# A change to a kernel

A Trainium2 kernel in Tile. Each change is traced through the code before it is run; then its result is given, and at the end why.

## The inputs

From the reference program:

~~~python
D_MODEL = 1024
BATCH = 1
SEQ = 512
DEPTH = 1
MIX_WIDTH = D_MODEL // 2
N_BRANCH = 4
EPS = 1e-6
RWKV_HEAD_DIM = 64
RWKV_HEADS = MIX_WIDTH // RWKV_HEAD_DIM
RWKV_DECAY_LORA = 64
RWKV_A_LORA = 64
RWKV_G_LORA = 128
RWKV_DECAY_SCALE = 0.6065306597
RWKV_GN_EPS = 64e-5
GLA_HEADS = 4
GLA_DK = MIX_WIDTH // 2
GLA_DV = MIX_WIDTH
GLA_GATE_LORA = 16
GLA_TAU = 16.0
GLA_CHUNK = 16
MLSTM_HEADS = 4
MLSTM_DQK = MIX_WIDTH // 2
MLSTM_DV = MIX_WIDTH
MLSTM_CONV = 4
MLSTM_CHUNK = 64
SSD_HEADS = 8
SSD_HEAD_DIM = MIX_WIDTH // SSD_HEADS
SSD_GROUPS = 2
SSD_HPG = SSD_HEADS // SSD_GROUPS
SSD_STATE = 128
SSD_CONV = 4
SSD_CHUNK = 128
SSD_CONV_DIM = MIX_WIDTH + 2 * SSD_GROUPS * SSD_STATE
D_FF = 2816
FFN_CONV = 3
RWKV_IN = 3 * MIX_WIDTH + RWKV_DECAY_LORA + RWKV_A_LORA + RWKV_G_LORA
GLA_IN = 2 * GLA_DK + 2 * GLA_DV + GLA_GATE_LORA
MLSTM_IN = 2 * MLSTM_DQK + 2 * MLSTM_DV + 2 * MLSTM_HEADS
SSD_IN = MIX_WIDTH + SSD_CONV_DIM + SSD_HEADS
GATE_IN = N_BRANCH * D_MODEL
~~~

The reference program's inputs, by name, type and shape:

~~~text
x: float32 [1, 512, 1024]
mix_norm_g: float32 [1, 1024]
w_in: float32 [1, 1024, 10528]
rwkv_mu: float32 [1, 1792]
rwkv_w0: float32 [1, 512]
rwkv_w_up: float32 [1, 64, 512]
rwkv_a0: float32 [1, 512]
rwkv_a_up: float32 [1, 64, 512]
rwkv_g_up: float32 [1, 128, 512]
rwkv_k_k: float32 [1, 512]
rwkv_k_a: float32 [1, 512]
rwkv_r_k: float32 [1, 8, 64]
rwkv_gn_g: float32 [1, 512]
rwkv_gn_b: float32 [1, 512]
gla_f_up: float32 [1, 16, 256]
gla_f_bias: float32 [1, 256]
gla_norm_g: float32 [1, 128]
mlstm_conv_w: float32 [1, 4, 512]
mlstm_conv_b: float32 [1, 512]
mlstm_i_bias: float32 [1, 4]
mlstm_f_bias: float32 [1, 4]
mlstm_norm_g: float32 [1, 512]
ssd_conv_w: float32 [1, 4, 1024]
ssd_conv_b: float32 [1, 1024]
ssd_dt_bias: float32 [1, 8]
ssd_a_log: float32 [1, 8]
ssd_d: float32 [1, 8]
ssd_norm_g: float32 [1, 512]
branch_proj: float32 [1, 4, 512, 1024]
w_out: float32 [1, 1024, 1024]
ffn_norm_g: float32 [1, 1024]
ffn_up: float32 [1, 1024, 5632]
ffn_conv_w: float32 [1, 3, 5632]
ffn_conv_b: float32 [1, 5632]
ffn_down: float32 [1, 2816, 1024]
final_norm_g: float32 [1024]
~~~

## The kernel

This version passes the check below. Parts that the changes do not touch are left out, as marked.

~~~python
from contextlib import ExitStack, nullcontext
import numpy as np
import concourse.bass as bass
import concourse.tile as tile
from concourse import mybir
from concourse._compat import with_exitstack
F32 = mybir.dt.float32
F32R = mybir.dt.float32r
AF = mybir.ActivationFunctionType
ALU = mybir.AluOpType
PSUM = bass.MemoryType.PSUM
DRAM = bass.MemoryType.DRAM
P = 128
T = 512
D = 1024
KD = D // P
MIX = 512
D_FF = 2816
NF = D_FF // P
EPS = 1e-6
GN_EPS = 64e-5
DECAY = 0.6065306597
FA, FB, FC, FD, FG = 0, 1792, 3344, 4888, 6432
HD = 64
C = 64
NCH = T // C
NB = T // P
TAPS = {}
NRAW = 3
Q = dict(
    P_lo=0, P_p0=200, P_small=400, P_gv=400, P_gqk=1, P_x=200, P_go=30, P_br1=60, P_z=60, P_p1=60, P_br3=600, P_m=60, P_ga0=0, P_br0=30, P_ga2=30, P_br2=600, split=800, NA=8, NA2=7, L_x=1, L_go=1, L_br1=0, L_g=0, L_p1=1, L_br3=2, L_m=1, E_kn=0, E_kp=0, E_ak=3, E_b1=0, E_b2=1, E_k1=0, E_k2=0, E_at=0, E_lw=3, E_bl=3, E_bm=1, E_U=0, E_go=0, E_xd=0, E_ah=1, E_dd=0, E_e1=2, C_uv=0, C_zm=0, C_y2=1, C_ga=0, C_yt=0, C_gv=1, C_kt=0, C_u=0, C_go=0, C_mv=1, C_xt=1, C_bt=1, C_sn=0, C_wo=0, WM=5, WO=1, ZP=0, YT2=0,
)
DOM = dict(WM=[2, 3, 4, 5, 6, 7], WO=[0, 1, 2, 3], ZP=[0, 1, 2], E_kn=[0], E_go=[0], E_U=[0])
PARTS = None
NW, NWC, NWG, NWS, NWM, NTH = 11, 2, 14, 16, 13, 2
def _head_cols(base, hf, j):
    heads = (4 * hf + j, 4 * hf + 2 + j)
    return np.concatenate([base + h * HD + np.arange(HD) for h in heads])
def _perm():
    return np.concatenate([_head_cols(0, hf, j) for hf in range(2) for j in range(2)])
# ... lines 41 to 44 left out
    for hf in range(2):
# ... lines 46 to 65 left out
FM = _fm_order()
FM_NAMES = list(FM)
FM_AT = {n: i for i, n in enumerate(FM_NAMES)}
TM_COLS = {"gv": FB + 512, "sz": FD, "mv": FC + 512}
TM_AT = {n: 4 * i for i, n in enumerate(TM_COLS)}
_PF = [("mu", 14), ("w0", 4), ("a0", 4), ("kk", 4), ("ka", 4), ("rk", 4), ("gng", 4), ("gnb", 4),
# ... lines 72 to 77 left out
NPF = _n
def _consts():
    s = np.arange(P)[:, None]
    t = np.arange(P)[None, :]
    ident = (s == t).astype(np.float32)
    causal = (s <= t).astype(np.float32)
    bd32 = causal * (s // 32 == t // 32)
    s6, t6 = np.arange(P)[:, None] % 64, np.arange(64)[None, :]
    inc, st = (s6 <= t6).astype(np.float32), (s6 < t6).astype(np.float32)
    maskz = np.concatenate([inc, st, st, inc], axis=1)
    i2 = (s6 == t6).astype(np.float32)
    lo, hi, no = np.arange(P) < 64, np.arange(P) >= 64, np.zeros(P, bool)
    ob = np.stack([lo, hi, no, no, no, no, lo, hi], axis=1).astype(np.float32)
    return np.ascontiguousarray(np.concatenate([ident, causal, bd32, maskz, i2, ob], axis=1, dtype=np.float32))
_CW = [("ident", 128), ("causal", 128), ("bd32", 128), ("maskz", 256), ("i2", 64), ("ob", 8)]
C_AT, _n = {}, 0
for _name, _k in _CW:
    C_AT[_name] = (_n, _n + _k)
    _n += _k
NC_ = _n
# ... lines 98 to 112 left out
    pm = _perm()
# ... lines 114 to 138 left out
def kernel_body(ctx: ExitStack, tc: tile.TileContext, A, out):
    nc = tc.nc
    V, S, G, PE = nc.vector, nc.scalar, nc.gpsimd, nc.tensor
    def EN(k, j=0):
        return G if (Q["E_" + k] >> j) & 1 else V
    def CP(k):
        return V.tensor_copy if Q["C_" + k] else S.copy
    def hp_(k):
        return tc.high_priority(Q["P_" + k]) if Q["P_" + k] else nullcontext()
    def on(p):
        return PARTS is None or p in PARTS
    def tap(name, ap):
        if name in TAPS:
            nc.sync.dma_start(TAPS[name], ap)
    cp = ctx.enter_context(tc.tile_pool(name="cp", bufs=1))
    rpad = ctx.enter_context(tc.tile_pool(name="rpad", bufs=1, side="right"))
    rpad.tile([P, 56], F32, name="rpad")
    wp = ctx.enter_context(tc.tile_pool(name="wp", bufs=1))
    ps_ctx = ExitStack()
    psd = ps_ctx.enter_context(tc.tile_pool(name="psd", bufs=3, space=PSUM))
    psr = ps_ctx.enter_context(tc.tile_pool(name="psr", bufs=3, space=PSUM))
    psm = ps_ctx.enter_context(tc.tile_pool(name="psm", bufs=2, space=PSUM))
    dense = [psd]
    dr = ctx.enter_context(tc.tile_pool(name="dr", bufs=1, space=DRAM))
    def pd():
        return dense[0].tile([P, T], F32, tag="d", name="psd")
    wide, turn = [False], [0]
    def pm():
        turn[0] += 1
        if wide[0] and turn[0] % Q["WM"] > Q["WO"]:
            return pr_()
        return psm.tile([P, T], F32, tag="m", name="psm")
    def pr_():
        return psr.tile([P, T], F32, tag="r", name="psr")
    cst = cp.tile([P, NC_], F32, name="cst")
    pf = cp.tile([P, NPF], F32, name="pf")
    K = {n: cst[:, a:b] for n, (a, b) in C_AT.items()}
    ident = K["ident"]
    def col(name, i=0, lo=0, hi=P):
        return pf[lo:hi, PF_AT[name] + i:PF_AT[name] + i + 1]
    def w_tiles():
        return (wp.tile([P, 512], F32R, tag="hi", name="hi", bufs=3), wp.tile([P, 512], F32R, tag="lo", name="lo", bufs=3))
    def split_h(src, h, tiles=None, eng=V):
        raw = wp.tile([P, 512], F32, tag="raw", name="raw", bufs=NRAW)
        nc.sync.dma_start(raw, src[:, 512 * h:512 * h + 512])
        hi, lo = tiles or w_tiles()
        with tc.high_priority(Q["split"]):
            S.copy(hi, raw)
            eng.tensor_tensor(lo, raw, hi.bitcast(F32), op=ALU.subtract)
        return hi, lo
    pl = [0]
    def split_w(src, tiles=(None, None), eng=V):
        return [split_h(src, h, tiles[h], G if (pl[0] >> h) & 1 else eng) for h in range(2)]
    def mm3(ps, lh, ll, rh, rl, first, last):
        PE.matmul(ps, lh, rh, start=first, stop=False)
        PE.matmul(ps, lh, rl, start=False, stop=False)
        PE.matmul(ps, ll, rh, start=False, stop=last)
    x_v = A["x"].rearrange("(b p) d -> p b d", p=P)
    mhalf = cp.tile([P, 32], F32, name="mhalf")
    V.memset(mhalf, -0.5)
    one = cp.tile([P, 1], F32, name="one")
    V.memset(one, 1.0)
    def rpow(dst, src, scale, eps):
        w = src.shape[-1]
        V.tensor_scalar(dst, src, scalar1=scale, scalar2=eps, op0=ALU.mult, op1=ALU.add)
        return G.tensor_tensor(dst, dst, mhalf[0:dst.shape[0], 0:w], op=ALU.pow)
    def split_fm(hi, lo, ps):
        S.copy(hi, ps)
        V.tensor_tensor(lo, ps, hi.bitcast(F32), op=ALU.subtract)
    warm = cp.tile([P, 1], F32, name="warm")
    S.activation(warm, one, AF.Square)
    uh = cp.tile([P, KD, T], F32R, name="uh")
    ul = cp.tile([P, KD, T], F32R, name="ul")
    def norm_T(xt, gb, b, pool, dh, dl, nb_=1, banks=None):
        sq = pool.tile([P, D], F32, tag="sq", name="sq", bufs=nb_)
        ss = pool.tile([P, 1], F32, tag="ss", name="ss", bufs=2)
        S.activation(sq, xt, AF.Square, accum_out=ss)
        r = rpow(ss, ss, 1.0 / D, EPS)
        un = pool.tile([P, D], F32, tag="un", name="un", bufs=nb_)
        V.scalar_tensor_tensor(un, xt, ss, gb, op0=ALU.mult, op1=ALU.mult)
        for q in range(2):
            ps = (banks or [pm])[(2 * b + q) % len(banks or [pm])]()
            for k in range(4):
                PE.transpose(ps[:, k * P:(k + 1) * P], un[:, (4 * q + k) * P:(4 * q + k + 1) * P], ident)
            pv = ps.rearrange("p (k t) -> p k t", k=4)
            split_fm(dh[:, 4 * q:4 * q + 4, b * P:(b + 1) * P], dl[:, 4 * q:4 * q + 4, b * P:(b + 1) * P], pv)
        return r
    def fm_halves(jobs, eng=V):
        ws = [split_w(src, tiles, eng) for src, tiles in jobs]
        pss = [pd() for _ in jobs]
        for h in range(2):
            ts = slice(256 * h, 256 * h + 256)
            for w, ps in zip(ws, pss):
                for k in range(KD):
                    hi, lo = w[k // 4]
                    ks = slice((k % 4) * P, (k % 4 + 1) * P)
                    mm3(ps[:, ts], hi[:, ks], lo[:, ks], uh[:, k, ts], ul[:, k, ts], k == 0, k == KD - 1)
        return pss
    p0 = ExitStack()
    np_ = p0.enter_context(tc.tile_pool(name="np", bufs=1, side="right", reuse_waits="tile"))
    xt = np_.tile([P, NB, D], F32, name="xt")
    g1 = np_.tile([P, D], F32, name="g1")
# ... lines 241 to 243 left out
    for b in range(1, NB):
        nc.sync.dma_start(xt[:, b], x_v[:, b])
    for b in range(NB):
        norm_done = norm_T(xt[:, b], g1, b, np_, uh, ul, 2, [pr_, pd, pr_, pm])
    pair = lambda: (np_.tile([P, 512], F32R, tag="wh", name="wh", bufs=4), np_.tile([P, 512], F32R, tag="wl", name="wl", bufs=4))
# ... lines 249 to 254 left out
    mp = ctx.enter_context(tc.tile_pool(name="mp", bufs=1))
    def fm(name):
        w = split_w(A["wfm"][FM_AT[name]])
        ps = pd()
        for k in range(KD):
            hi, lo = w[k // 4]
            ks = slice((k % 4) * P, (k % 4 + 1) * P)
            mm3(ps, hi[:, ks], lo[:, ks], uh[:, k], ul[:, k], k == 0, k == KD - 1)
        return ps
# ... lines 264 to 283 left out
    def t2(pool=None):
        pl, n = pool or wpool
        return pl.tile([P, T], F32, tag="w", name="w", bufs=n)
    def resets(n):
        m = t2()
        G.memset(m, 1.0)
        G.memset(m[:, 0:T:n], 0.0)
        return m
    mp.tile([P, 16], F32, name="mpad")
    dskip = mp.tile([P, 8], F32, name="dskip")
    nc.sync.dma_start(dskip, A["gvec"][3 * D:3 * D + 8].partition_broadcast(P))
    V.tensor_scalar(dskip, dskip, scalar1=0.5, scalar2=None, op0=ALU.mult)
    omu = mp.tile([P, 14], F32, name="omu")
    V.tensor_scalar(omu, pf[:, PF_AT["mu"]:PF_AT["mu"] + 14], scalar1=-1.0, scalar2=1.0, op0=ALU.mult, op1=ALU.add)
    hwa = mp.tile([P, 8], F32, name="hwa")
    V.tensor_scalar(hwa, pf[:, PF_AT["w0"]:PF_AT["w0"] + 8], scalar1=0.5, scalar2=None, op0=ALU.mult)
    oka = mp.tile([P, 4], F32, name="oka")
    V.tensor_scalar(oka, pf[:, PF_AT["ka"]:PF_AT["ka"] + 4], scalar1=-1.0, scalar2=1.0, op0=ALU.mult, op1=ALU.add)
    hng = mp.tile([P, 5], F32, name="hng")
# ... lines 303 to 305 left out
    def ob():
        return mp.tile([P, T], F32, tag="ob", name="ob", bufs=4)
    def out_tiles(i):
        oh = br.tile([P, 4, T], F32R, tag="oh", name=f"oh{i}", bufs=1)
        ol = br.tile([P, 4, T], F32R, tag="ol", name=f"ol{i}", bufs=1)
        return oh, ol
    def emit_out(name, os_):
        oh, ol = out_tiles(name)
        for j in range(4):
            S.copy(oh[:, j], os_[j])
            G.tensor_tensor(ol[:, j], os_[j], oh[:, j].bitcast(F32), op=ALU.subtract)
        tap(name + "oh", oh.bitcast(F32))
        tap(name + "ol", ol.bitcast(F32))
        return oh, ol
    def gate(i, j):
        pg = fm(f"gt{i * 8 + j}")
        th = br.tile([P, T], F32, tag="th", name="th", bufs=NTH)
        S.activation(th, pg, AF.Tanh, scale=0.5)
        return th
    def gates_ahead(i, js):
        gd = dr.tile([KD, P, T], F32, name=f"gd{i}")
        for j in js:
            nc.sync.dma_start(gd[j], gate(i, j))
        return gd, js
    def branch(i, oh, ol, kind, mh=None, ml=None, ahead=(None, ()), js=range(KD)):
        w = None
        for j in js:
            if j % 2 == 0:
                w = split_w(A["bp"][i * 4 + j // 2])
            if j in ahead[1]:
                th = br.tile([P, T], F32, tag="th", name="th", bufs=NTH)
# ... lines 337 to 344 left out
            if kind == "first":
                merged[j] = br.tile([P, T], F32, tag="mg", name=f"mg{j}", bufs=KD)
# ... lines 347 to 355 left out
    def shift(ps, mi):
        y = t2()
        S.activation(y, ps, AF.Identity, scale=omu[:, mi:mi + 1])
        V.scalar_tensor_tensor(y[:, 1:T], ps[:, 0:T - 1], col("mu", mi), y[:, 1:T], op0=ALU.mult, op1=ALU.add)
        return y
    rs64, W = [None], {}
    def rwkv_lo():
        rs64[0] = rpp.tile([P, T], F32, tag="pp", name="rs64", bufs=3)
        G.memset(rs64[0], 1.0)
        G.memset(rs64[0][:, 0:T:C], 0.0)
        W["wau"] = rpp.tile([P, 512], F32, tag="pp", name="wau", bufs=3)
        nc.sync.dma_start(W["wau"], A["wau"])
        W["gup"] = rpp.tile([P, 512], F32, name="gup")
        nc.sync.dma_start(W["gup"], A["gup"])
        W["rkb"] = rpp.tile([P, 4, HD], F32, name="rkb")
        V.tensor_copy(W["rkb"], pf[:, PF_AT["rk"]:PF_AT["rk"] + 4].unsqueeze(2).to_broadcast([P, 4, HD]))
        wa = rpp.tile([P, T], F32, tag="pp", name="wa", bufs=3)
        ps = ps_lo[0]
        S.activation(wa, ps, AF.Identity, scale=omu[:, 0:1])
        V.scalar_tensor_tensor(wa[:, 1:T], ps[:, 0:T - 1], col("mu", 0), wa[:, 1:T], op0=ALU.mult, op1=ALU.add)
        S.activation(wa[0:64], wa[0:64], AF.Tanh)
        sg = rpp.tile([P, T], F32, name="sg")
        ps = ps_lo[1]
        S.activation(sg, ps, AF.Identity, scale=omu[:, 1:2])
        V.scalar_tensor_tensor(sg[:, 1:T], ps[:, 0:T - 1], col("mu", 1), sg[:, 1:T], op0=ALU.mult, op1=ALU.add)
        S.activation(sg, sg, AF.Tanh, scale=0.5)
        V.tensor_scalar(sg, sg, scalar1=0.5, scalar2=0.5, op0=ALU.mult, op1=ALU.add)
        return wa, sg
    def rwkv_proj(hf):
# ... lines 385 to 393 left out
        nq = dr.tile([P, 16], F32, name=f"nq{hf}")
        nc.sync.dma_start(nq.rearrange("(r q) t -> r (q t)", r=4), sq[0:4])
        nn = mp.tile([P, 16], F32, tag="nn", name="nn", bufs=1)
        nc.sync.dma_start(nn, nq)
        V.tensor_scalar(nn, nn, scalar1=1e-24, scalar2=None, op0=ALU.max)
        G.tensor_tensor(nn, nn, mhalf[:, 0:16], op=ALU.pow)
        nd = dr.tile([2, 2, T], F32, name=f"nd{hf}")
# ... lines 401 to 405 left out
        rs = [shift(fm(f"r{hf}{j}"), m0 + 2 + j) for j in range(2)]
# ... lines 407 to 414 left out
    def rwkv_half(hf, wa, sg, os_, ks, rs, vs, nb):
        m0 = 2 + 6 * hf
        jt = lambda j: 2 * hf + j
        UV = [None] * NCH
        for pr in range(NCH // 2):
            psv = pr_()
            for j in range(2):
                PE.transpose(psv[:, j * P:(j + 1) * P], vs[j][:, pr * P:(pr + 1) * P], ident)
            for par in range(2):
                c = 2 * pr + par
                UV[c] = rp.tile([P, 4, HD], F32, tag="uv", name=f"uv{hf}{c}", bufs=8)
                rr = slice(64 * par, 64 * par + 64)
                CP("uv")(UV[c][rr].rearrange("p a b -> p (a b)"), psv[rr, 0:256])
        bks, krs, rks = [], [], []
        Dk = rp.tile([P, 2, NCH], F32, tag="Dk", name="Dk", bufs=2)
        for j in range(2):
# ... lines 431 to 447 left out
            EN("at", j).tensor_scalar(at, at, scalar1=0.5, scalar2=0.5, op0=ALU.mult, op1=ALU.add)
            kn = nb[j]
            EN("kn", j).scalar_tensor_tensor(kn, ks[j], col("kk", jj), nb[j], op0=ALU.mult, op1=ALU.mult)
# ... lines 451 to 455 left out
            bk = rp.tile([P, NCH, P], F32, tag="b4", name="bk", bufs=3)
            bk4 = bk.rearrange("p (a b) (h c) -> p a (b h) c", a=4, h=2)
            v4 = lambda t_: t_.rearrange("p (a b c) -> p a b c", a=4, b=2)
            EN("b1", j).tensor_tensor(bk4[:, :, 0:4:3, :], v4(kp), v4(E2), op=ALU.mult)
            EN("b2", j).tensor_tensor(bk4[:, :, 1:3, :], v4(at), v4(E2), op=ALU.mult)
            kr = rp.tile([P, NCH, 3, C], F32, tag="kr", name="kr", bufs=2)
            v3 = lambda t_: t_.rearrange("p (a c) -> p a c", c=C)
            EN("k1", j).tensor_tensor(kr[:, :, 1], v3(rs[j]), v3(E3), op=ALU.mult)
            for h2 in range(2):
                rr = slice(64 * h2, 64 * h2 + 64)
                sl, il = (2, 0) if h2 == 0 else (0, 2)
                EN("k2", j).tensor_tensor(kr[rr, :, sl, 1:C], v3(kn)[rr, :, 1:C], v3(E3)[rr, :, 0:C - 1], op=ALU.mult)
                G.tensor_copy(kr[rr, :, sl, 0:1], v3(kn)[rr, :, 0:1])
                with tc.issue_after(norm_done.ins):
                    G.tensor_copy(kr[rr, :, il], K["i2"][rr].unsqueeze(1).to_broadcast([64, NCH, C]))
            G.tensor_tensor(kp, kp, rs[j], op=ALU.mult)
            bks.append(bk)
            krs.append(kr)
            rks.append(kp)
        bvs = []
        psb = [pr_(), pr_()]
# ... lines 477 to 479 left out
        for h2 in range(2):
# ... lines 481 to 483 left out
        lr = dr.tile([64, 32, 64], F32, name=f"lr{hf}")
        zms, GA = [], [None] * NCH
        for pr in range(NCH // 2):
            zm = rp.tile([P, 2, 2, 384], F32, tag="zm", name=f"zm{hf}{pr}", bufs=4)
            z4 = [pr_().rearrange("p (u t) -> p u t", u=4) for _ in range(2)]
            for par in range(2):
                for j in range(2):
                    c = 2 * pr + par
                    for m in range(2):
                        mr = slice(64 * m, 64 * m + 64)
                        for h2 in range(2):
                            rr = slice(64 * h2, 64 * h2 + 64)
                            rhs = krs[j][rr, c, 1 - h2:3 - h2, :]
                            PE.matmul(z4[h2][mr, 2 * par + j], bks[j][rr, c, mr], rhs.rearrange("p a b -> p (a b)"), start=True, stop=True)
            for h2 in range(2):
                zo = 64 + 128 * h2
                V.tensor_tensor(zm.rearrange("p q j t -> p (q j) t")[:, :, zo:zo + 128], z4[h2],
                                K["maskz"][:, 128 * h2:128 * h2 + 128].unsqueeze(1).to_broadcast([P, 4, 128]), op=ALU.mult)
            psb = pr_()
            for par in range(2):
                for j in range(2):
                    q = 2 * par + j
                    PE.transpose(psb[:, q * P:(q + 1) * P], bks[j][:, 2 * pr + par, :], ident)
            CP("zm")(zm.rearrange("p q j (s t) -> p (q j) s t", s=6)[:, :, 0:6:5, :], psb.rearrange("p (q s t) -> p q s t", q=4, s=2))
            for par in range(2):
                c = 2 * pr + par
                a = 64 if par == 0 else 0
                cs = 4 * (par * 4 + pr)
                nc.sync.dma_start(lr[:, cs:cs + 4, :].rearrange("s (j x) t -> s j (x t)", j=2), zm[a:a + 64, par, :, 128:256])
            zms.append(zm)
        Ls = rp.tile([P, 32, 32], F32, tag="b4", name="Ls", bufs=3)
        for i in range(2):
            nc.sync.dma_start(Ls[32 * i:32 * i + 32], lr[32 * i:32 * i + 32, :, 32 * i:32 * i + 32].rearrange("s u t -> u s t"))
        M = rp.tile([P, 32, 32], F32, tag="b4", name="Mi", bufs=3)
        Ls, M = Ls[0:64], M[0:64]
        Mf = M.rearrange("p a b -> p (a b)")
        tmpf = rp.tile([P, 256], F32, tag="xs", name="Mt", bufs=1)[0:64]
# ... lines 521 to 529 left out
        mnd = dr.tile([64, 32, 32], F32, name=f"mnd{hf}")
        mtd = dr.tile([64, 32, 32], F32, name=f"mtd{hf}")
        nc.sync.dma_start(mnd, M)
        nc.sync.dma_start(mtd, Ls)
        MT = rp.tile([P, 16, 64], F32, tag="MT", name="MT", bufs=1)
        MN = rp.tile([P, T], F32, tag="wc", name="MN", bufs=NWC).rearrange("p (u t) -> p u t", u=16)
        G.memset(MT, 0.0)
        for par in range(2):
            a = 64 if par == 0 else 0
            for i in range(2):
                u0 = i * 32 + par * 16
                nc.sync.dma_start(MT[a + 32 * i:a + 32 * i + 32, :, 32 * i:32 * i + 32], mtd[u0:u0 + 16].rearrange("u s t -> s u t"))
            nc.sync.dma_start(MN[a:a + 32], mnd[par * 16:par * 16 + 16].rearrange("u t s -> t u s"))
        ps1 = pr_()
        p1 = ps1.rearrange("p (u t) -> p u t", u=16)
        Y2 = rp.tile([P, T], F32, tag="wc", name="Y2", bufs=NWC).rearrange("p (u t) -> p u t", u=16)
        ps2 = pr_()
        p2 = ps2.rearrange("p (u t) -> p u t", u=16)
        base = (64, 0)
        for pr in range(4):
            for j in range(2):
                for h2 in range(2):
                    u = pr * 4 + j * 2 + h2
                    o = 160 + 64 * h2
                    for par, a in enumerate(base):
                        PE.matmul(p1[a + 32:a + 64, u], zms[pr][a:a + 32, par, j, o:o + 32], MN[a:a + 32, u], start=True, stop=True)
        for a in base:
            CP("y2")(Y2[a + 32:a + 64], p1[a + 32:a + 64])
        for u in range(16):
# ... lines 559 to 562 left out
        Yt = rp.tile([P, NCH, 2, HD], F32, tag="b4", name="Yt", bufs=3)
        def make_ga(c):
            pr, par = c // 2, c % 2
            a = 64 if par == 0 else 0
            vr = slice(64 - a, 128 - a)
            psa = pr_()
            GA[c] = rp.tile([P, 2, 2, HD], F32, tag="ga", name=f"ga{hf}{c}", bufs=2)
            for j in range(2):
                for h2 in range(2):
                    orow = slice(64 - 64 * h2, 128 - 64 * h2)
                    o = 128 + 64 * h2
                    PE.matmul(psa[orow, j * HD:(j + 1) * HD], zms[pr][vr, par, j, o:o + 64], UV[c][vr, 2 * h2 + j], start=True, stop=True)
            for h2 in range(2):
                orow = slice(64 - 64 * h2, 128 - 64 * h2)
                CP("ga")(GA[c][orow, h2].rearrange("p a b -> p (a b)"), psa[orow, 0:128])
                if c == 0:
                    G.memset(GA[c][64 * h2:64 * h2 + 64, h2], 0.0)
        make_ga(0)
        for c in range(NCH):
            pr, par = c // 2, c % 2
            a = 64 if par == 0 else 0
            ur = slice(a, a + 64)
            if c < NCH - 1:
                make_ga(c + 1)
            zm, uv, ga = zms[pr], UV[c], GA[c]
            psx = pr_()
            x4 = psx.rearrange("p (u t) -> p u t", t=HD)
            for h2 in range(2):
                for j in range(2):
                    PE.matmul(x4[ur, 2 * h2 + j], krs[j][:, c, 2 - 2 * h2], ga[:, h2, j], start=True, stop=True)
            xs = rp.tile([P, 256], F32, tag="xs", name="xs", bufs=1)
            V.tensor_scalar(xs[ur], psx[ur, 0:256], scalar1=-1.0, scalar2=None, op0=ALU.mult)
            for h2 in range(2):
                for j in range(2):
                    PE.matmul(x4[ur, 4 + 2 * h2 + j], MT[ur, pr * 4 + j * 2 + h2, :], xs[ur, (2 * h2 + j) * HD:(2 * h2 + j + 1) * HD], start=True, stop=True)
            V.tensor_copy(uv[ur].rearrange("p a b -> p (a b)"), psx[ur, 256:512])
            psy = [pr_(), pr_()]
            if c:
                for j in range(2):
                    for m in range(2):
                        for h2 in range(2):
                            rr = slice(64 * h2, 64 * h2 + 64)
                            PE.matmul(psy[h2][64 * m:64 * m + 64, j * HD:(j + 1) * HD], krs[j][rr, c, h2 + m], ga[rr, h2, j], start=(j == 0), stop=False)
            for h2 in range(2):
                rr = slice(64 * h2, 64 * h2 + 64)
                yr = slice(64 - 64 * h2, 128 - 64 * h2)
                for j in range(2):
                    lz = zm[:, par, j, 256 * h2:256 * h2 + 128]
                    PE.matmul(psy[h2][:, j * HD:(j + 1) * HD], lz, uv[:, 2 * h2 + j], start=(c == 0 and j == 0), stop=(j == 1))
                if c < NCH - 1:
                    V.tensor_tensor(GA[c + 1][rr, h2], psy[h2][rr, 0:128].rearrange("p (j v) -> p j v", j=2),
                                    Dk[rr, :, c:c + 1].to_broadcast([64, 2, HD]), op=ALU.mult)
                CP("yt")(Yt[yr, c].rearrange("p a b -> p (a b)"), psy[h2][yr, 0:128])
        tap(f"Yt{hf}", Yt)
        m1 = rp.tile([P, 16], F32, tag="gm", name="gm", bufs=1)
        Yv = Yt.rearrange("p c j v -> p (c j) v")
        V.tensor_reduce(m1, Yv, axis=mybir.AxisListType.X, op=ALU.add)
        V.tensor_scalar(m1, m1, scalar1=1.0 / HD, scalar2=None, op0=ALU.mult)
        V.tensor_tensor(Yv, Yv, m1.unsqueeze(2).to_broadcast([P, 16, HD]), op=ALU.subtract)
        sq = rp.tile([P, 16, HD], F32, tag="b4", name="gsq", bufs=3)
        S.activation(sq, Yv, AF.Square)
        v1 = rp.tile([P, 16], F32, tag="gv", name="gv", bufs=1)
        V.tensor_reduce(v1, sq, axis=mybir.AxisListType.X, op=ALU.add)
        rpow(v1, v1, 1.0 / HD, GN_EPS)
        V.tensor_tensor(Yv, Yv, v1.unsqueeze(2).to_broadcast([P, 16, HD]), op=ALU.mult)
        o2 = [mp.tile([P, T], F32, tag="oa", name="oa", bufs=2) for _ in range(2)] if hf == 0 else [ob(), ob()]
        for q in range(2):
# ... lines 630 to 633 left out
            for h2 in range(2):
                S.activation(o2[h2][:, 256 * q:256 * q + 256].rearrange("p (c t) -> p c t", c=4), pv[:, :, 1 - h2, :], AF.Identity,
                             scale=col("gng", 2 * hf + h2), bias=col("gnb", 2 * hf + h2))
        for h2 in range(2):
            jn = 2 * hf + h2
# ... lines 639 to 643 left out
    lsg = mp.tile([P, T], F32, name="lsg")
    Z = {}
    def small():
        Z["fup"] = fup = gA.tile([16, 256], F32, name="fup")
        nc.sync.dma_start(fup, A["fup"])
        Z["smt"] = smt = gA.tile([P, T], F32, name="smt")
# ... lines 650 to 655 left out
        S.activation(smt, ps, AF.Identity, bias=col("smb"))
        ab = t2()
        S.activation(ab, ps, AF.Abs, bias=col("smb"))
        S.activation(ab, ab, AF.Exp, scale=-1.0)
        S.activation(lsg, ab, AF.Ln, bias=one)
# ... lines 661 to 663 left out
    def gla():
# ... lines 665 to 677 left out
        qz = gA.tile([P, 16, 2, 32], F32, name="qz")
        for h2 in range(2):
# ... lines 680 to 684 left out
        for p in range(2):
# ... lines 686 to 698 left out
            dk = mp.tile([P, 16], F32, tag="gdk", name="gdk", bufs=2)
# ... lines 700 to 716 left out
            U = [t2() for _ in range(4)]
# ... lines 718 to 758 left out
    def gla_out(os_):
# ... lines 760 to 765 left out
        rn = mp.tile([P, 16], F32, tag="grn", name="grn", bufs=1)
# ... lines 767 to 777 left out
    def row_bcast(rn, n, name):
        pst = pm()
        PE.transpose(pst[0:4 * n, 0:P], rn, ident)
        nt = mp.tile([4 * n, P], F32, tag="nt", name="nt", bufs=1)
        V.tensor_copy(nt, pst[0:4 * n, 0:P])
        nd = dr.tile([n, T], F32, name=name)
# ... lines 784 to 790 left out
    def conv4(ps, w, b, n, i, pool=None):
        y = t2(pool)
        S.activation(y, ps, AF.Identity, scale=col(w, 3 * n + i), bias=col(b, i))
        for k in range(3):
            d = 3 - k
            V.scalar_tensor_tensor(y[:, d:T], ps[:, 0:T - d], col(w, k * n + i), y[:, d:T], op0=ALU.mult, op1=ALU.add)
        th = t2(pool)
        S.activation(th, y, AF.Tanh, scale=0.5)
        V.scalar_tensor_tensor(y, th, 1.0, y, op0=ALU.add, op1=ALU.mult)
        return y
    def mlstm_proj():
        q = [conv4(fm(f"mq{i}"), "mcw", "mcb", 4, i, (wk, NW)) for i in range(4)]
        vt = []
        for b in range(NB):
            v = wk.tile([P, 4, P + 1], F32, tag="w", name="mv", bufs=NW)
# ... lines 806 to 809 left out
        for h in range(4):
            pg = fm(f"mo{h}")
            th = ob() if h < 2 else rpp.tile([P, T], F32, tag="pp", name="mo", bufs=3)
# ... lines 813 to 816 left out
    def mlstm(q, vt, gs):
# ... lines 818 to 821 left out
        V.tensor_tensor_scan(B[fr], data0=ones[fr], data1=lsg[fr], initial=0.0, op0=ALU.mult, op1=ALU.add)
        S.copy(g[fr], lsg[32:36])
        V.tensor_tensor(g[fr], g[fr], B[fr], op=ALU.subtract)
        V.tensor_tensor_scan(M[fr], data0=g[fr], data1=g[fr], initial=0.0, op0=ALU.max, op1=ALU.max)
        V.tensor_tensor(lf[fr], B[fr], M[fr], op=ALU.add)
        V.tensor_scalar(lf[fr], lf[fr], scalar1=-80.0, scalar2=None, op0=ALU.max)
        S.activation(lf[fr], lf[fr], AF.Exp, scale=-1.0)
        md = dr.tile([4, T], F32, name="md")
# ... lines 830 to 839 left out
        gt = mp.tile([P, NB, 8], F32, tag="mgt", name="mgt", bufs=1)
        V.tensor_copy(gt.rearrange("p a b -> p (a b)"), pst[:, 0:32])
        os_ = []
        for h in range(4):
# ... lines 844 to 850 left out
                G.tensor_tensor(dd[:, 0:P], dd[:, 0:P], K["causal"], op=ALU.mult)
# ... lines 852 to 856 left out
            st = mp.tile([P, NB, 2], F32, tag="mst", name="mst", bufs=2)
# ... lines 858 to 877 left out
    def ssd_x():
        return [conv4(fm(f"sx{i}"), "scw", "scb", 8, i, (wk, NW)) for i in range(8)]
    def ssd(sp, X):
# ... lines 881 to 883 left out
        ea = mp.tile([P, 1], F32, name="ea")
        S.activation(ea, col("sma"), AF.Exp)
        V.tensor_scalar(ah[sr], dt[sr], scalar1=ea[sr], scalar2=-1.0, op0=ALU.mult, op1=ALU.mult)
        rs = resets(P)
        V.tensor_tensor_scan(rs[sr], data0=rs[sr], data1=ah[sr], initial=0.0, op0=ALU.mult, op1=ALU.add)
        ah = rs
        ad = dr.tile([8, T], F32, name="ad")
# ... lines 891 to 896 left out
        tk = mp.tile([P, NB, 2, 8], F32, tag="stk", name="stk", bufs=1)
# ... lines 898 to 900 left out
        for b in range(NB):
            bs = slice(b * P, (b + 1) * P)
            ahb = sp.tile([P, 8, P], F32, tag="sab", name="sab", bufs=2)
            nc.sync.dma_start(ahb, ad[:, bs].partition_broadcast(P))
            dtk, atk = tk[:, b, 0], tk[:, b, 1]
            f = mp.tile([P, 4, 8], F32, tag="sf", name="sf", bufs=2)
# ... lines 907 to 927 left out
            G.tensor_tensor(ahb, ahb, K["causal"].unsqueeze(1).to_broadcast([P, 8, P]), op=ALU.mult)
            psc = pm()
            psb = pm()
            Bt = sp.tile([P, 2, P], F32, tag="sbt", name="sbt", bufs=2)
# ... lines 932 to 962 left out
    def ssd_z():
        zz = [t2() for _ in range(NB)]
        def zuse(b, n, ps):
            z = zz[b][:, n * 256:n * 256 + 256]
            S.activation(z, ps, AF.Tanh, scale=0.5)
            V.scalar_tensor_tensor(z, z, 1.0, ps, op0=ALU.add, op1=ALU.mult)
        with hp_("z"):
            tm("sz", zuse)
        return zz
    def ssd_out(yn, zz):
        f = mp.tile([P, NB], F32, name="sfn")
# ... lines 974 to 990 left out
    def region(name, n, **kw):
        c = ExitStack()
        p = c.enter_context(tc.tile_pool(name=name, bufs=1, reuse_waits="tile", **kw))
        wpool[:] = [p, n]
        return c
# ... lines 996 to 998 left out
    rpp = rpp_ctx.enter_context(tc.tile_pool(name="rpp", bufs=1))
# ... lines 1000 to 1004 left out
    rp = wpool[0]
# ... lines 1006 to 1014 left out
    with hp_("x"):
        X = ssd_x()
# ... lines 1017 to 1045 left out
    rp = wpool[0]
# ... lines 1047 to 1073 left out
    mo = mo_ctx.enter_context(tc.tile_pool(name="mo", bufs=1, reuse_waits="tile"))
    mh = mo.tile([P, KD, T], F32R, name="mh")
    ml = mo.tile([P, KD, T], F32R, name="ml")
    wo_ctx = ExitStack()
    op = wo_ctx.enter_context(tc.tile_pool(name="op", bufs=1, reuse_waits="tile"))
    woh = op.tile([P, 16, 512], F32R, name="woh")
    wol = op.tile([P, 16, 512], F32R, name="wol")
# ... lines 1081 to 1083 left out
    hp = ctx.enter_context(tc.tile_pool(name="hp", bufs=1, side="right", reuse_waits="tile"))
    h2 = hp.tile([P, NB, D], F32, name="h2")
    gb2 = hp.tile([P, D], F32, name="gb2")
    nc.sync.dma_start(gb2, A["gvec"][D:2 * D].partition_broadcast(P))
    gb3 = hp.tile([P, D], F32, name="gb3")
    nc.sync.dma_start(gb3, A["gvec"][2 * D:3 * D].partition_broadcast(P))
    hw_ctx = ExitStack()
    hw = hw_ctx.enter_context(tc.tile_pool(name="hw", bufs=1, side="right", reuse_waits="tile"))
    wx = [hw.tile([P, 512], F32R, name=n) for n in ("wxh", "wxl")]
    hx = ExitStack()
    np_ = hx.enter_context(tc.tile_pool(name="nq", bufs=1, side="right", reuse_waits="tile"))
    for i in range(16):
        raw = wp.tile([P, 512], F32, tag="raw", name="raw", bufs=NRAW)
# ... lines 1097 to 1099 left out
    for b in range(NB):
        bs = slice(b * P, (b + 1) * P)
        xr = np_.tile([P, D], F32, tag="xr", name="xr", bufs=1)
# ... lines 1103 to 1120 left out
    psf = ctx.enter_context(tc.tile_pool(name="psf", bufs=8, space=PSUM, reuse_waits="tile"))
    dense[0] = psf
    fp = ctx.enter_context(tc.tile_pool(name="fp", bufs=1, reuse_waits="tile"))
    ah = fp.tile([P, NF, T], F32R, name="ah")
    al = fp.tile([P, NF, T], F32R, name="al")
    def up(i, j):
        w = split_w(A["up"][2 * i + j])
        ps = pd()
        for k in range(KD):
            hi, lo = w[k // 4]
            ks = slice((k % 4) * P, (k % 4 + 1) * P)
            mm3(ps, hi[:, ks], lo[:, ks], uh[:, k], ul[:, k], k == 0, k == KD - 1)
        return ps
    def conv3(i, j, ps):
        n = j * NF + i
        y = fp.tile([P, T], F32, tag="y", name="y", bufs=6)
        S.activation(y, ps, AF.Identity, scale=col("fcw", 2 * 44 + n), bias=col("fcb", n))
        for k in range(2):
            d = 2 - k
            V.scalar_tensor_tensor(y[:, d:T], ps[:, 0:T - d], col("fcw", k * 44 + n), y[:, d:T], op0=ALU.mult, op1=ALU.add)
        return y
# ... lines 1142 to 1144 left out
        G.tensor_tensor(yv, yg, yv, op=ALU.mult)
        S.copy(ah[:, i], yv)
        G.tensor_tensor(al[:, i], yv, ah[:, i].bitcast(F32), op=ALU.subtract)
    KT = 3
    ss0 = fp.tile([P, NB], F32, name="ss0")
    ss1 = fp.tile([P, NB], F32, name="ss1")
    def down(ps, b, k, w):
        hi, lo = w
        bs = slice(b * P, (b + 1) * P)
        PE.matmul(ps, ah[:, k, bs], hi, start=(k == 0), stop=False)
        PE.matmul(ps, ah[:, k, bs], lo, start=False, stop=False)
        PE.matmul(ps, al[:, k, bs], hi, start=False, stop=(k == NF - 1))
    for n in range(2):
# ... lines 1158 to 1160 left out
        for k in range(NF):
            late = n == 1 and k >= NF - KT
            tiles = tuple(fp.tile([P, 512], F32R, tag="y", name="wl", bufs=6) for _ in range(2)) if late else None
# ... lines 1164 to 1188 left out
def kernel(**inputs):
# ... lines 1190 to 1194 left out
    for name, a in packed.items():
        arrays[f"in_{name}_dram"] = a
        aps[name] = nc.dram_tensor(f"in_{name}_dram", a.shape, mybir.dt.from_np(a.dtype), kind="ExternalInput").ap()
    out = nc.dram_tensor("out_0_dram", (1, T, D), F32, kind="ExternalOutput").ap()
# ... lines 1199 to 1203 left out
~~~

## The check

Each version is built for the chip and then run in the instruction-level simulator with its race detector on. The run must end, and the outputs must be finite and agree with the reference within bounds. A version can fail by a data race, a semaphore race, a deadlock, NaN or inf, wrong values, a read of memory that it has not written, or a refusal by the build. The simulator fills memory that was never written with NaN and refuses most reads of bytes that still belong to an earlier tile. Tile gives a tile its slot at its first write; tiles of one tag take their slots in the order in which the code first writes them, while other ready work may be reordered; a deadlock over slots is found when the kernel is built.

## Change 1, to the kernel above

~~~diff
--- before.py
+++ after.py
@@ -84,12 +84,11 @@
     bd32 = causal * (s // 32 == t // 32)
     s6, t6 = np.arange(P)[:, None] % 64, np.arange(64)[None, :]
     inc, st = (s6 <= t6).astype(np.float32), (s6 < t6).astype(np.float32)
-    maskz = np.concatenate([inc, st, st, inc], axis=1)
-    i2 = (s6 == t6).astype(np.float32)
+    maskz = np.concatenate([inc, st], axis=1)
     lo, hi, no = np.arange(P) < 64, np.arange(P) >= 64, np.zeros(P, bool)
     ob = np.stack([lo, hi, no, no, no, no, lo, hi], axis=1).astype(np.float32)
-    return np.ascontiguousarray(np.concatenate([ident, causal, bd32, maskz, i2, ob], axis=1, dtype=np.float32))
-_CW = [("ident", 128), ("causal", 128), ("bd32", 128), ("maskz", 256), ("i2", 64), ("ob", 8)]
+    return np.ascontiguousarray(np.concatenate([ident, causal, bd32, maskz, ob], axis=1, dtype=np.float32))
+_CW = [("ident", 128), ("causal", 128), ("bd32", 128), ("maskz", 128), ("ob", 8)]
 C_AT, _n = {}, 0
 for _name, _k in _CW:
     C_AT[_name] = (_n, _n + _k)
@@ -244,7 +243,7 @@
     for b in range(1, NB):
         nc.sync.dma_start(xt[:, b], x_v[:, b])
     for b in range(NB):
-        norm_done = norm_T(xt[:, b], g1, b, np_, uh, ul, 2, [pr_, pd, pr_, pm])
+        norm_T(xt[:, b], g1, b, np_, uh, ul, 2, [pr_, pd, pr_, pm])
     pair = lambda: (np_.tile([P, 512], F32R, tag="wh", name="wh", bufs=4), np_.tile([P, 512], F32R, tag="wl", name="wl", bufs=4))
     ps_lo = fm_halves([(A["wfm"][FM_AT[n]], (pair(), pair())) for n in ("wa", "gl")], G)
     nc.sync.dma_start(pf, A["pf"])
@@ -415,16 +414,18 @@
     def rwkv_half(hf, wa, sg, os_, ks, rs, vs, nb):
         m0 = 2 + 6 * hf
         jt = lambda j: 2 * hf + j
-        UV = [None] * NCH
+        ur = lambda par, h2: slice(64, 128) if par == h2 else slice(0, 64)
+        vr = lambda par, h2: ur(1 - par, h2)
+        Vp = []
         for pr in range(NCH // 2):
             psv = pr_()
             for j in range(2):
                 PE.transpose(psv[:, j * P:(j + 1) * P], vs[j][:, pr * P:(pr + 1) * P], ident)
-            for par in range(2):
-                c = 2 * pr + par
-                UV[c] = rp.tile([P, 4, HD], F32, tag="uv", name=f"uv{hf}{c}", bufs=8)
-                rr = slice(64 * par, 64 * par + 64)
-                CP("uv")(UV[c][rr].rearrange("p a b -> p (a b)"), psv[rr, 0:256])
+            vp = rp.tile([P, 2, 2 * HD], F32, tag="vp", name=f"vp{hf}{pr}", bufs=4)
+            S.copy(vp[:, 0], psv[:, 0:P])
+            for i in range(2):
+                V.tensor_copy(vp[64 - 64 * i:128 - 64 * i, 1], psv[64 * i:64 * i + 64, P:2 * P])
+            Vp.append(vp)
         bks, krs, rks = [], [], []
         Dk = rp.tile([P, 2, NCH], F32, tag="Dk", name="Dk", bufs=2)
         for j in range(2):
@@ -458,16 +459,11 @@
             v4 = lambda t_: t_.rearrange("p (a b c) -> p a b c", a=4, b=2)
             EN("b1", j).tensor_tensor(bk4[:, :, 0:4:3, :], v4(kp), v4(E2), op=ALU.mult)
             EN("b2", j).tensor_tensor(bk4[:, :, 1:3, :], v4(at), v4(E2), op=ALU.mult)
-            kr = rp.tile([P, NCH, 3, C], F32, tag="kr", name="kr", bufs=2)
+            kr = rp.tile([P, NCH, 2, C], F32, tag="kr", name="kr", bufs=2)
             v3 = lambda t_: t_.rearrange("p (a c) -> p a c", c=C)
-            EN("k1", j).tensor_tensor(kr[:, :, 1], v3(rs[j]), v3(E3), op=ALU.mult)
-            for h2 in range(2):
-                rr = slice(64 * h2, 64 * h2 + 64)
-                sl, il = (2, 0) if h2 == 0 else (0, 2)
-                EN("k2", j).tensor_tensor(kr[rr, :, sl, 1:C], v3(kn)[rr, :, 1:C], v3(E3)[rr, :, 0:C - 1], op=ALU.mult)
-                G.tensor_copy(kr[rr, :, sl, 0:1], v3(kn)[rr, :, 0:1])
-                with tc.issue_after(norm_done.ins):
-                    G.tensor_copy(kr[rr, :, il], K["i2"][rr].unsqueeze(1).to_broadcast([64, NCH, C]))
+            EN("k1", j).tensor_tensor(kr[:, :, 0], v3(rs[j]), v3(E3), op=ALU.mult)
+            EN("k2", j).tensor_tensor(kr[:, :, 1, 1:C], v3(kn)[:, :, 1:C], v3(E3)[:, :, 0:C - 1], op=ALU.mult)
+            G.tensor_copy(kr[:, :, 1, 0:1], v3(kn)[:, :, 0:1])
             G.tensor_tensor(kp, kp, rs[j], op=ALU.mult)
             bks.append(bk)
             krs.append(kr)
@@ -482,9 +478,9 @@
             V.tensor_tensor(bv, psb[h2], vs[h2], op=ALU.mult)
             bvs.append(bv)
         lr = dr.tile([64, 32, 64], F32, name=f"lr{hf}")
-        zms, GA = [], [None] * NCH
+        zms = []
         for pr in range(NCH // 2):
-            zm = rp.tile([P, 2, 2, 384], F32, tag="zm", name=f"zm{hf}{pr}", bufs=4)
+            zm = rp.tile([P, 2, 2, 2, 192], F32, tag="zm", name=f"zm{hf}{pr}", bufs=4)
             z4 = [pr_().rearrange("p (u t) -> p u t", u=4) for _ in range(2)]
             for par in range(2):
                 for j in range(2):
@@ -493,23 +489,25 @@
                         mr = slice(64 * m, 64 * m + 64)
                         for h2 in range(2):
                             rr = slice(64 * h2, 64 * h2 + 64)
-                            rhs = krs[j][rr, c, 1 - h2:3 - h2, :]
-                            PE.matmul(z4[h2][mr, 2 * par + j], bks[j][rr, c, mr], rhs.rearrange("p a b -> p (a b)"), start=True, stop=True)
+                            mo_ = 64 * (m ^ h2)
+                            PE.matmul(z4[h2][mo_:mo_ + 64, 2 * par + j], bks[j][rr, c, mr], krs[j][rr, c].rearrange("p a b -> p (a b)"), start=True, stop=True)
+            zq = zm.rearrange("p q j h t -> p (q j) h t")
             for h2 in range(2):
-                zo = 64 + 128 * h2
-                V.tensor_tensor(zm.rearrange("p q j t -> p (q j) t")[:, :, zo:zo + 128], z4[h2],
-                                K["maskz"][:, 128 * h2:128 * h2 + 128].unsqueeze(1).to_broadcast([P, 4, 128]), op=ALU.mult)
+                V.tensor_tensor(zq[:, :, h2, 0:128], z4[h2], K["maskz"].unsqueeze(1).to_broadcast([P, 4, 128]), op=ALU.mult)
             psb = pr_()
             for par in range(2):
                 for j in range(2):
                     q = 2 * par + j
                     PE.transpose(psb[:, q * P:(q + 1) * P], bks[j][:, 2 * pr + par, :], ident)
-            CP("zm")(zm.rearrange("p q j (s t) -> p (q j) s t", s=6)[:, :, 0:6:5, :], psb.rearrange("p (q s t) -> p q s t", q=4, s=2))
-            for par in range(2):
-                c = 2 * pr + par
-                a = 64 if par == 0 else 0
-                cs = 4 * (par * 4 + pr)
-                nc.sync.dma_start(lr[:, cs:cs + 4, :].rearrange("s (j x) t -> s j (x t)", j=2), zm[a:a + 64, par, :, 128:256])
+            pb = psb.rearrange("p (q s t) -> p q s t", q=4, s=2)
+            V.tensor_copy(zq[:, :, 0, 128:192], pb[:, :, 0])
+            for i in range(2):
+                S.copy(zq[64 - 64 * i:128 - 64 * i, :, 1, 128:192], pb[64 * i:64 * i + 64, :, 1])
+            for rh in range(2):
+                a = 64 - 64 * rh
+                cs = 16 * rh + 4 * pr
+                for h2 in range(2):
+                    nc.sync.dma_start(lr[:, cs:cs + 4, :].rearrange("s (j x) t -> s j x t", x=2)[:, :, h2], zm[a:a + 64, rh ^ h2, :, h2, 64:128])
             zms.append(zm)
         Ls = rp.tile([P, 32, 32], F32, tag="b4", name="Ls", bufs=3)
         for i in range(2):
@@ -534,12 +532,12 @@
         MT = rp.tile([P, 16, 64], F32, tag="MT", name="MT", bufs=1)
         MN = rp.tile([P, T], F32, tag="wc", name="MN", bufs=NWC).rearrange("p (u t) -> p u t", u=16)
         G.memset(MT, 0.0)
-        for par in range(2):
-            a = 64 if par == 0 else 0
+        for rh in range(2):
+            a = 64 - 64 * rh
             for i in range(2):
-                u0 = i * 32 + par * 16
+                u0 = i * 32 + rh * 16
                 nc.sync.dma_start(MT[a + 32 * i:a + 32 * i + 32, :, 32 * i:32 * i + 32], mtd[u0:u0 + 16].rearrange("u s t -> s u t"))
-            nc.sync.dma_start(MN[a:a + 32], mnd[par * 16:par * 16 + 16].rearrange("u t s -> t u s"))
+            nc.sync.dma_start(MN[a:a + 32], mnd[rh * 16:rh * 16 + 16].rearrange("u t s -> t u s"))
         ps1 = pr_()
         p1 = ps1.rearrange("p (u t) -> p u t", u=16)
         Y2 = rp.tile([P, T], F32, tag="wc", name="Y2", bufs=NWC).rearrange("p (u t) -> p u t", u=16)
@@ -550,9 +548,8 @@
             for j in range(2):
                 for h2 in range(2):
                     u = pr * 4 + j * 2 + h2
-                    o = 160 + 64 * h2
-                    for par, a in enumerate(base):
-                        PE.matmul(p1[a + 32:a + 64, u], zms[pr][a:a + 32, par, j, o:o + 32], MN[a:a + 32, u], start=True, stop=True)
+                    for rh, a in enumerate(base):
+                        PE.matmul(p1[a + 32:a + 64, u], zms[pr][a:a + 32, rh ^ h2, j, h2, 96:128], MN[a:a + 32, u], start=True, stop=True)
         for a in base:
             CP("y2")(Y2[a + 32:a + 64], p1[a + 32:a + 64])
         for u in range(16):
@@ -561,58 +558,61 @@
         for a in base:
             S.activation(MT[a:a + 32, :, 32:64], p2[a:a + 32], AF.Copy, scale=-1.0)
         Yt = rp.tile([P, NCH, 2, HD], F32, tag="b4", name="Yt", bufs=3)
-        def make_ga(c):
+        hh = [(h2, slice(64 * h2, 64 * h2 + 64)) for h2 in range(2)]
+        jc = lambda j, o=0: slice(o + j * HD, o + (j + 1) * HD)
+        def zv(c):
             pr, par = c // 2, c % 2
-            a = 64 if par == 0 else 0
-            vr = slice(64 - a, 128 - a)
-            psa = pr_()
-            GA[c] = rp.tile([P, 2, 2, HD], F32, tag="ga", name=f"ga{hf}{c}", bufs=2)
+            psx = pr_()
             for j in range(2):
-                for h2 in range(2):
-                    orow = slice(64 - 64 * h2, 128 - 64 * h2)
-                    o = 128 + 64 * h2
-                    PE.matmul(psa[orow, j * HD:(j + 1) * HD], zms[pr][vr, par, j, o:o + 64], UV[c][vr, 2 * h2 + j], start=True, stop=True)
-            for h2 in range(2):
-                orow = slice(64 - 64 * h2, 128 - 64 * h2)
-                CP("ga")(GA[c][orow, h2].rearrange("p a b -> p (a b)"), psa[orow, 0:128])
-                if c == 0:
-                    G.memset(GA[c][64 * h2:64 * h2 + 64, h2], 0.0)
-        make_ga(0)
+                for h2, rr in hh:
+                    q = vr(par, h2)
+                    PE.matmul(psx[ur(par, h2), jc(j)], zms[pr][q, par, j, h2, 64:128], Vp[pr][q, h2, jc(j)], start=(j == 0), stop=(c == 0 and j == 1))
+            return psx
+        st = None
+        psx = zv(0)
         for c in range(NCH):
             pr, par = c // 2, c % 2
-            a = 64 if par == 0 else 0
-            ur = slice(a, a + 64)
-            if c < NCH - 1:
-                make_ga(c + 1)
-            zm, uv, ga = zms[pr], UV[c], GA[c]
-            psx = pr_()
-            x4 = psx.rearrange("p (u t) -> p u t", t=HD)
-            for h2 in range(2):
-                for j in range(2):
-                    PE.matmul(x4[ur, 2 * h2 + j], krs[j][:, c, 2 - 2 * h2], ga[:, h2, j], start=True, stop=True)
-            xs = rp.tile([P, 256], F32, tag="xs", name="xs", bufs=1)
-            V.tensor_scalar(xs[ur], psx[ur, 0:256], scalar1=-1.0, scalar2=None, op0=ALU.mult)
-            for h2 in range(2):
-                for j in range(2):
-                    PE.matmul(x4[ur, 4 + 2 * h2 + j], MT[ur, pr * 4 + j * 2 + h2, :], xs[ur, (2 * h2 + j) * HD:(2 * h2 + j + 1) * HD], start=True, stop=True)
-            V.tensor_copy(uv[ur].rearrange("p a b -> p (a b)"), psx[ur, 256:512])
-            psy = [pr_(), pr_()]
+            zm, last = zms[pr], c == NCH - 1
             if c:
                 for j in range(2):
-                    for m in range(2):
-                        for h2 in range(2):
-                            rr = slice(64 * h2, 64 * h2 + 64)
-                            PE.matmul(psy[h2][64 * m:64 * m + 64, j * HD:(j + 1) * HD], krs[j][rr, c, h2 + m], ga[rr, h2, j], start=(j == 0), stop=False)
-            for h2 in range(2):
-                rr = slice(64 * h2, 64 * h2 + 64)
-                yr = slice(64 - 64 * h2, 128 - 64 * h2)
+                    for h2, rr in hh:
+                        PE.matmul(psx[ur(par, h2), jc(j)], krs[j][rr, c, 1], st[rr, jc(j)], start=False, stop=(j == 1))
+            xs = rp.tile([P, 256], F32, tag="xs", name="xs", bufs=1)[:, 0:P]
+            V.tensor_scalar(xs, psx[:, 0:P], scalar1=-1.0, scalar2=None, op0=ALU.mult)
+            psy = pr_()
+            kinds = [(P, 0)] if last else [(0, 128), (P, 0)]
+            for i, (o, zo) in enumerate(kinds):
                 for j in range(2):
-                    lz = zm[:, par, j, 256 * h2:256 * h2 + 128]
-                    PE.matmul(psy[h2][:, j * HD:(j + 1) * HD], lz, uv[:, 2 * h2 + j], start=(c == 0 and j == 0), stop=(j == 1))
-                if c < NCH - 1:
-                    V.tensor_tensor(GA[c + 1][rr, h2], psy[h2][rr, 0:128].rearrange("p (j v) -> p j v", j=2),
-                                    Dk[rr, :, c:c + 1].to_broadcast([64, 2, HD]), op=ALU.mult)
-                CP("yt")(Yt[yr, c].rearrange("p a b -> p (a b)"), psy[h2][yr, 0:128])
+                    for h2, rr in hh:
+                        q = vr(par, h2)
+                        PE.matmul(psy[rr, jc(j, o)], zm[q, par, j, h2, zo:zo + 64], Vp[pr][q, h2, jc(j)], start=(i == 0 and j == 0), stop=False)
+            if c:
+                for j in range(2):
+                    for h2, rr in hh:
+                        PE.matmul(psy[rr, jc(j, P)], krs[j][rr, c, 0], st[rr, jc(j)], start=False, stop=False)
+            for j in range(2):
+                for h2, rr in hh:
+                    q = ur(par, h2)
+                    PE.matmul(psx[q, jc(j, P)], MT[q, pr * 4 + j * 2 + h2, :], xs[q, jc(j)], start=True, stop=True)
+            uu = rp.tile([P, 2 * HD], F32, tag="uu", name="uu", bufs=2)
+            V.tensor_copy(uu, psx[:, P:2 * P])
+            if not last:
+                psx = zv(c + 1)
+            for i, (o, zo) in enumerate(kinds):
+                for j in range(2):
+                    for h2, rr in hh:
+                        q = ur(par, h2)
+                        PE.matmul(psy[rr, jc(j, o)], zm[q, par, j, h2, zo:zo + 64], uu[q, jc(j)], start=False, stop=(i == len(kinds) - 1 and j == 1))
+            if not last:
+                sn = rp.tile([P, 2 * HD], F32, tag="st", name="st", bufs=2)
+                src = psy[:, 0:P]
+                if c:
+                    V.tensor_tensor(sn, src, st, op=ALU.add)
+                    src = sn
+                s3 = lambda t_: t_.rearrange("p (j v) -> p j v", j=2)
+                V.tensor_tensor(s3(sn), s3(src), Dk[:, :, c:c + 1].to_broadcast([P, 2, HD]), op=ALU.mult)
+                st = sn
+            CP("yt")(Yt[:, c].rearrange("p a b -> p (a b)"), psy[:, P:2 * P])
         tap(f"Yt{hf}", Yt)
         m1 = rp.tile([P, 16], F32, tag="gm", name="gm", bufs=1)
         Yv = Yt.rearrange("p c j v -> p (c j) v")
@@ -632,7 +632,7 @@
                 PE.transpose(ps[:, c * P:(c + 1) * P], Yt[:, 4 * q + c].rearrange("p j v -> p (j v)"), ident)
             pv = ps.rearrange("p (c s t) -> p c s t", c=4, s=2)
             for h2 in range(2):
-                S.activation(o2[h2][:, 256 * q:256 * q + 256].rearrange("p (c t) -> p c t", c=4), pv[:, :, 1 - h2, :], AF.Identity,
+                S.activation(o2[h2][:, 256 * q:256 * q + 256].rearrange("p (c t) -> p c t", c=4), pv[:, :, h2, :], AF.Identity,
                              scale=col("gng", 2 * hf + h2), bias=col("gnb", 2 * hf + h2))
         for h2 in range(2):
             jn = 2 * hf + h2
~~~

### Trace

1. The hunks, in order.
   - `maskz` shrinks to `inc, st` (128 columns) and `i2` goes.
   - `norm_done` goes, along with the `issue_after` that used it.
   - `UV` (tag `uv`, 8 bufs) becomes `vp` (4 bufs).
   - `kr` drops from three slots to two.
   - `zm` becomes `[P,2,2,2,192]`; the z4 output rows become `mo_ = 64*(m^h2)`.
   - The `psb` copies and `lr` DMAs are re-indexed. `MT`, `MN` and `p1` are indexed by `rh`.
   - `make_ga` becomes `zv`. The scan loop uses one `psx` and one `psy` bank per chunk, plus tags `uu` and `st`.
   - The final transpose reads `pv[:, :, h2]`.

2. Space. `uv` was 8 x 1024 B and `vp` is 4 x 1024 B. `kr` falls from 2 x 6144 to 2 x 4096 B. `zm` stays at 1536 floats. `ga` was 2 x 1024 B; `uu` and `st` are 4 x 512 B. `cst` loses 192 floats. Nothing grows.

3. Constants. The printed uses of `K["i2"]` and of `maskz` beyond column 128 are all replaced. `kr` slot 0 is r and slot 1 is kn, matching `inc, st`. `norm_done` has no other printed reader. Column 0 of `kr` slot 1 is written by `G.tensor_copy` and columns 1:C by `k2`, so the tile is complete.

4. Do the V rows match? `bk4[:, :, 0:4:3]` puts kp at (par 0, m 0) and (par 1, m 1); `at` takes the other two. With `mo_ = 64*(m^h2)`, kp lands low, high, high, low for (par,h2) = (0,0), (1,0), (0,1), (1,1). `vr` gives the same list. `vp[:, 0]` keeps its halves and `vp[64 - 64 * i:128 - 64 * i, 1]` swaps them, so tokens of par 0 lie high for h2=1. The old index `UV[.., 2*h2+j]` was `psv` tile h2, half j, which is `Vp[.., h2, jc(j)]`. The rows agree.

5. Does `lr` agree with `MT`? The U rows `ur(par,h2)` are high exactly when par == h2, so rh = par^h2, and `zm[a:a + 64, rh ^ h2, :, h2, 64:128]` selects them. The destination unit is 16rh+4pr+2j+h2. Later `MT[q, pr * 4 + j * 2 + h2, :]` on q = ur reads that unit. `p1` uses `rh ^ h2` and columns 96:128, the same lower block as before. The two DMAs per rh write alternate x and do not overlap.

6. Does the algebra hold? The state is (st + kp'V + at'U) times Dk, where the identity matmul formerly added st. At c=0 st is absent and `if c` guards every read. `kinds` drops the state part at c=7, and `sn` is then skipped. `Yt[:, c]` now has h2 in natural order, matched by `pv[:, :, h2]`. Values agree.

7. Could a start flag erase a partial sum? In `zv`, start at j=0 goes to each half, and j=1 finds the bits clear and overwrites. The kn matmuls at c>0 add. `MT` with start=True at columns P.. clears bits over the whole bank, but columns 0:P are already complete and read into `xs`; the data stays. In `psy`, start is set only at i=0, j=0, once per half, and the column ranges are disjoint. No sum is lost.

8. Slots in `psr` (3). During c: psx(c), psy(c), then psx(c+1). psy(c+1) takes the slot of psx(c), which is freed by the `uu` copy. That copy precedes `zv(c + 1)` and needs nothing later. No cycle.

9. Operands. Each matmul has lhsT and rhs on the same partitions. Vector instructions have at most one PSUM input. PSUM is read only by V or S. `V.tensor_tensor(sn, src, st)` has one SBUF input. `xs`, `uu` and `st` are written over all 128 partitions before use.

10. Which row tiles write one bank and quadrant? All loop matmuls have K=64 and write 64 partitions, so they use row tile low or high in one tiling mode. The Trainium skill's PSUM page states that two TensorE writes from different row tiles of one mode into one bank x quadrant collide, and that software must order them. The old code kept them apart: `psy = [pr_(), pr_()]` by h2, and its zm matmuls used all 128 rows. `z4` is still split by h2. `p1` has rows 64 to quadrant 3 and rows 0 to quadrant 1, different quadrants.

11. `psx` at c=1 (par 1, h2 0): `zv` reads rows high and writes low; then `krs[j][rr, c, 1]` reads rows low and writes low. Is this ordered? The second needs `st`, made on V from psy(0) after its U matmuls, which were issued after `zv(1)`. Matmuls complete in program order, so that wait covers `zv(1)`. The same holds for c=3, 5 and 7. `MT` waits for `xs`. Closed.

12. `psy` at c=0: V rows for h2=0 are low and write low; U rows are high and write low. The U matmuls wait for `uu`, which follows the MT matmuls issued after every V matmul. Closed. At c=2 the V matmuls and `krs[j][rr, c, 0]` share their row tile (vr(0,h2) = rr). Closed.

13. `psy` at c=1: vr(1,0) = ur(0,0) = high. The last V trip (i=1, j=1) issues (h2=0) rows 64-127 into psy[0:64], columns 192:256, then (h2=1) rows 0-63 into psy[64:128]. Next is `PE.matmul(psy[rr, jc(j, P)], krs[j][rr, c, 0], st[rr, jc(j)], start=False, stop=False)` with j=0, h2=0: rows 0-63 into psy[0:64], columns 128:192. Is there a wait between? Its `st` was already awaited by the psx matmuls of the same trip, `krs` is old, and the bank is held by the same engine. Nothing waits on the V matmuls. Queue order is all that remains, and the skill's TensorE page says matmuls on different row tiles run concurrently, starting about 4 ns apart. The single matmul between them targets the other half of the bank and is no barrier. Rows high and rows low can therefore write quadrants 0-1 of one bank together. h2=1 mirrors this on quadrants 2-3.

14. At c=7 `kinds` is `[(P, 0)]`, and the same pair follows, accumulating into the same bank. All odd chunks of both halves `hf` have it.

15. Weighing. Layout, masks, flags, slots and space close. What stays open is the unordered pair of row tiles on `psy` at odd chunks, first at c=1, present on every schedule because no wait can fall between. It would show as a PSUM bank conflict, ahead of any wrong value. The remaining doubt is whether the detector treats queue order between those two matmuls as sufficient. The forecast is a data race.

Verdict before the run: it fails with a data race (chance of passing: 30 in 100).

### Result

The version failed with a data race.

~~~text
PsumBankConflict: PSUM bank conflict (core 0): PE WRITE(psr_1037) and the earlier PE WRITE(psr_1037) both use PSUM bank 3, partitions 0-31, and nothing orders them: the earlier instruction is PE instruction #862 and engine PE is only synchronized with PE instructions through #855. PSUM collision: two Tensor Engine matmuls from different row tiles (stationary operands at SBUF partitions 64 and 0, tiling mode 64x64) write the same PSUM bank quadrant (partitions 0-63 and 0-63) without ordering. The PE array runs different row tiles of one tiling mode concurrently; on trn2 this is NRT error 1004 (PSUM_COLLISION) at 4 or more fp32 columns per matmul and silently wrong sums at 1-2 columns.
Prior Instruction I-1044 :  PE Matmult out=[dt.float32@psr_1037_set+192:[[512, 64], [1, 64]]] in=[dt.float32@vp00_615_set+16448:[[256, 64], [1, 64]], dt.float32@zm00_706_set+99456:[[1536, 64], [1, 64]]] start_tensor_calc=False stop_tensor_calc=False tile_size=(64, 64) tile_position=(64, 0) 
Current Instruction I-1046 :  PE Matmult out=[dt.float32@psr_1037_set+128:[[512, 64], [1, 64]]] in=[dt.float32@st_1028_set:[[128, 64], [1, 64]], dt.float32@kr_664_set+128:[[1024, 64], [1, 64]]] start_tensor_calc=False stop_tensor_calc=False tile_size=(64, 64) tile_position=(0, 0) 
~~~

## Trying a fix

Step 13 found this fault: I-1044 is its high-row V matmul (`vp00`, `zm00`, columns 192:256), and I-1046 its low-row `krs`/`st` matmul (columns 128:192). At odd chunks, the state product must follow the U matmuls, whose `uu` wait covers V and whose rows it shares.

~~~diff
--- before.py
+++ after.py
@@ -587,5 +587,5 @@
                         q = vr(par, h2)
                         PE.matmul(psy[rr, jc(j, o)], zm[q, par, j, h2, zo:zo + 64], Vp[pr][q, h2, jc(j)], start=(i == 0 and j == 0), stop=False)
-            if c:
+            if c and par == 0:
                 for j in range(2):
                     for h2, rr in hh:
@@ -603,5 +603,9 @@
                     for h2, rr in hh:
                         q = ur(par, h2)
-                        PE.matmul(psy[rr, jc(j, o)], zm[q, par, j, h2, zo:zo + 64], uu[q, jc(j)], start=False, stop=(i == len(kinds) - 1 and j == 1))
+                        PE.matmul(psy[rr, jc(j, o)], zm[q, par, j, h2, zo:zo + 64], uu[q, jc(j)], start=False, stop=(par == 0 and i == len(kinds) - 1 and j == 1))
+            if par:
+                for j in range(2):
+                    for h2, rr in hh:
+                        PE.matmul(psy[rr, jc(j, P)], krs[j][rr, c, 0], st[rr, jc(j)], start=False, stop=(j == 1))
             if not last:
                 sn = rp.tile([P, 2 * HD], F32, tag="st", name="st", bufs=2)
~~~

At odd chunks U and `krs` both use rows `rr`, and the `uu` wait stands between V and U. Even chunks keep V and `krs` on one row tile before that wait. The sums keep their terms, and the last matmul into each half carries `stop`. No tile or byte is added. The remaining risk is a reordering that moves an MT matmul ahead of the V matmuls it should cover, or a later fault that this stop hid. Chance of passing: 80 in 100.

The patched version passed the check.

The run confirms that the race between V and the state product is gone; the patched version was not run on a chip. The patch cures it and gives up the state product's freedom to run before `uu` at odd chunks. "must follow the U matmuls" is too strong: a completion wait covering V, or an explicit drain between V and the state product, is enough. Nothing printed pins MT behind V (or, at even chunks, behind the state product), or `zv(c + 1)` before U; these places could be mended.

## Why change 1 failed

The deciding rule comes from the message and the Trainium skill's PSUM page: different row tiles of one tiling mode may not write one bank quadrant unless software orders them. Before the change, `psy[h2]` gave each set of 64-row matmuls a bank of its own with one row tile. The failing version would harm a chip: its matmuls are 64 fp32 columns wide, above the 4 from which error 1004 is measured.

The trace in hindsight. Step 13 decided it. Step 12 closes on "issued after every V matmul", and step 11 on `zv(1)` issued before the U matmuls. Both are only code order: ready work may be reordered, and the patched version passes while still resting on both. Step 12 also closes c=2 without weighing the state product against the U matmuls, which use the other row tile there; only the same code order puts the `uu` wait between them. Step 15's "present on every schedule because no wait can fall between" is overstated: the dependences let the scheduler issue the V matmuls on `psy` before the kn matmuls on `psx`, and the MT matmuls, which wait for `xs`, before `krs[j][rr, c, 0]`; in that order the wait for `xs` covers the V matmuls. The byte counts of step 2 and the row lists of steps 4 and 5 recount correctly. The result settles the doubt of step 15: the checker does not take queue order as enough between row tiles.

To carry over. When matmuls of fewer than 128 rows and of one tiling mode share a PSUM bank, list for each output quadrant the stationary start partition in issue order, for even and odd trips, and require a completion wait or an explicit drain at every change. Where that wait is reached through other matmuls, check that something pins their issue order, since Tile may reorder ready work.
